# A change to a kernel

A Trainium2 kernel in raw Bass. Each change is traced through the code before it is run; then its result is given, and at the end why.

## The inputs

From the reference program:

~~~python
D_MODEL = 1024
BATCH = 1
SEQ = 256
DEPTH = 2
N_MEM = 256
D_FF = 2816
EPS = 1e-6
GLA_HEADS = 4
GLA_DK = D_MODEL // 2 // GLA_HEADS
GLA_DV = D_MODEL // GLA_HEADS
GLA_GATE_RANK = 16
GLA_GATE_TAU = 16.0
GLA_CHUNK = 64
MLA_HEADS = 8
MLA_Q_RANK = 384
MLA_KV_RANK = 256
MLA_NOPE = 128
MLA_ROPE = 64
MLA_DV = 128
ROPE_BASE = 10000.0
Q_BLOCK = 128
MEM_HEADS = 4
MEM_DH = 128
MEM_Q_WIDTH = MEM_HEADS * MEM_DH
MIX_WIDTH = D_MODEL + MEM_Q_WIDTH
GLA_WIDTHS = (GLA_HEADS * GLA_DK, GLA_HEADS * GLA_DK, GLA_HEADS * GLA_DV,
              GLA_GATE_RANK, GLA_HEADS * GLA_DV, MEM_Q_WIDTH)
GLA_IN = sum(GLA_WIDTHS)
GLA_SPLITS = tuple(int(c) for c in np.cumsum(GLA_WIDTHS)[:-1])
MLA_WIDTHS = (MLA_Q_RANK, MLA_KV_RANK, MLA_ROPE, MEM_Q_WIDTH)
MLA_IN = sum(MLA_WIDTHS)
MLA_SPLITS = tuple(int(c) for c in np.cumsum(MLA_WIDTHS)[:-1])
N_GLA = (DEPTH + 1) // 2
N_MLA = DEPTH // 2
DEPTH_2 = 1
D_MIX = D_MODEL
D_LRU = D_MIX // 2
LRU_HEADS = 8
CONV_WIDTH = 4
LRU_C = 8.0
def setup_inputs(seed=0):
    out = dict(first_inputs(seed))
    for name, value in second_inputs(seed + 1).items():
        if name != "x":
            out[name + "_2"] = value
    return out
def setup_inputs(seed=0):
    import zlib
    import numpy as np
    out = dict(_drawn_inputs(seed))
    spreads = {}
    factors = {'ffn1_norm': 3.083,
     'ffn2_norm': 3.936,
     'mem_norm': 7.709,
     'memq_norm': 8.0,
     'memk_norm': 8.0,
     'gla_out_norm': 4.093,
     'mla_q_norm': 8.0,
     'mla_kv_norm': 8.0,
     'mla_qn_norm': 8.0,
     'mla_qr_norm': 8.0,
     'mla_kn_norm': 8.0,
     'mla_kr_norm': 8.0,
     'norm1_g_2': 4.01,
     'conv_b_2': 3.542,
     'lru_ba_f_2': 29.041,
     'lru_bx_f_2': 27.014,
     'lru_ba_b_2': 33.028,
     'lru_bx_b_2': 21.443,
     'norm2_g_2': 4.974,
     'normf_g_2': 22.856}
    for name, (base, spread) in spreads.items():
        noise = np.random.default_rng([zlib.crc32(name.encode()), seed]).standard_normal(out[name].shape)
        drawn = base * np.exp(spread * noise) if base else spread * noise
        out[name] = __import__('jax').numpy.asarray(drawn.astype(out[name].dtype))
    for name, factor in factors.items():
        out[name] = (out[name] * factor).astype(out[name].dtype)
    return out
~~~

## The kernel

This version passes the check below. Parts that the changes do not touch are left out, as marked.

~~~python
from contextlib import ExitStack
import concourse.bass as bass
from concourse import mybir
import numpy as np
ALU = mybir.AluOpType
ACT = mybir.ActivationFunctionType
AX = mybir.AxisListType
F32 = mybir.dt.float32
F32R = mybir.dt.float32r
BF16 = mybir.dt.bfloat16
I32 = mybir.dt.int32
P = 128
D = 1024
KD = D // P
T = 256
TT = T // P
FF = 2816
EPS = 1e-6
HALF = 512
CW = 256
NCH = FF // CW
N_EVEN, N_ODD = (NCH + 1) // 2, NCH // 2
NFFN = 4
GH, GDK, GDV, GRANK, GC = 4, 128, 256, 16, 64
# ... lines 25 to 34 left out
NE, CAP, FE = 16, 32, 2048
# ... lines 36 to 39 left out
SLOT = 2048
# ... lines 41 to 44 left out
def _pack(names):
    at = 0
# ... lines 47 to 85 left out
def fourier_constants():
# ... lines 87 to 90 left out
    scale = 1.0 / np.sqrt(T * P)
# ... lines 92 to 94 left out
def program(nc, A, out):
    ctx = ExitStack()
    with ctx:
        def sem(name):
            return ctx.enter_context(nc.semaphore(name))
        def place(name, n):
            at = -(-nc.sbuf_base // 32) * 32
            return ctx.enter_context(nc.sbuf_tensor(name, [P, n], F32)), at
        ARENA = 18328
        bulk, bulk_at = place("bulk", 10 * SLOT + ARENA)
        keep, keep_at = place("keep", 52736 - 10 * SLOT - ARENA)
# ... lines 106 to 109 left out
        def words(n):
            at = top[0]
# ... lines 112 to 114 left out
        xT = words(KD * T).rearrange("p (k t) -> p k t", k=KD)
        xn = words(TT * D).rearrange("p (t d) -> p t d", t=TT)
        xnT = words(KD * T).rearrange("p (k t) -> p k t", k=KD)
        ffnbuf = words(4 * 2 * CW)
        gate_sb = ffnbuf[:, 0:4 * CW].rearrange("p (b j t) -> p b j t", b=2, j=2)
        hid = ffnbuf[:, 4 * CW:8 * CW].rearrange("p (b j t) -> p b j t", b=2, j=2)
        memhat = words(KD * T).rearrange("p (k t) -> p k t", k=KD)
        memT = words(KD * T).rearrange("p (k t) -> p k t", k=KD)
# ... lines 123 to 134 left out
        xs = sq.rearrange("p (k t) -> p k t", k=KD)
        up_sb = sq[:, 2 * T:4 * T].rearrange("p (j t) -> p j t", j=2)
        rcol = small[:, 28:30]
        rounded = {}
        def hi(ap):
            n = 1
            for d in ap.shape[1:]:
                n *= d
            at = (bulk_at if ap.tensor.name == bulk.name else keep_at) + 4 * ap.offset
            key = (at, n)
            if key not in rounded:
                rounded[key] = nc.alloc_sbuf_tensor_at(f"part{at}", [P, n], F32R, offset=at)
# ... lines 147 to 152 stand in the diff
            return vec[:, base + i:base + i + 1]
        ps = ctx.enter_context(nc.psum_tensor("ps", [P, 8, HALF], F32))
        def bank(b):
            return ps[:, b, :]
        ybank = ps[:, 4:8, :].rearrange("p (t h) n -> p t h n", t=TT)
        def yT(k):
            return ps[:, 4 + k // 2, (k % 2) * T:(k % 2 + 1) * T]
# ... lines 160 to 190 left out
        gu_used = sem("gu_used")
        dn_used = sem("dn_used")
        gu_hi = sem("gu_hi")
# ... lines 194 to 200 stand in the diff
        hid_hi = sem("hid_hi")
        hid_ready = sem("hid_ready")
        y_done = sem("y_done")
# ... lines 204 to 220 left out
        sum_done = sem("sum_done")
# ... lines 222 to 306 left out
        def out_of(name):
            _, _, eng, n = where[name]
            return (act_out if eng == "act" else dve_out), n
        def tbank(name):
            return bank(where[name][1])
# ... lines 312 to 458 left out
        def mix_slot_free(eng, n):
# ... lines 460 to 466 left out
            L = what[-1]
# ... lines 468 to 483 left out
        for key in mix_slots[:-len(WOUT2)] + LATE + mix_slots[-len(WOUT2):]:
# ... lines 485 to 488 left out
            if what in ("wout0", "wout1"):
                L = int(what[-1])
# ... lines 491 to 531 left out
        def flat(ap):
            return ap.rearrange("p a b -> p (a b)")
        def v3(off, a, b):
# ... lines 535 to 540 stand in the diff
        catT = v3(0, CAT, T)
        catT_hi = v3(3072, CAT, T)
        memH = v3(15376, KD, T)
# ... lines 544 to 549 left out
        pp = memT.rearrange("p k t -> p (k t)").rearrange("p (b t m) -> p b t m", b=4, t=TT)
# ... lines 551 to 554 left out
        alow_w = view(17664, KD * GRANK).rearrange("p (k c) -> p k c", k=KD)
        alow_hi = view(18048, KD * GRANK).rearrange("p (k c) -> p k c", k=KD)
# ... lines 557 to 601 left out
        def after(eng, used, f, c):
            if isinstance(c, int) and c < 2 and f != 2:
                if f:
                    eng.wait_ge(used, NCH * f)
            else:
                eng.wait_ge(used, NCH * f + c - 1)
# ... lines 608 to 617 left out
        def _(sp):
            def w8(w, c0, n):
                return w.rearrange("(k p) n -> p k n", p=P)[:, :, c0:c0 + n]
            def gu_loads(f, c, b):
                L, second = f // 2, f % 2
                wg, wu = [A[f"ffn{second + 1}_w_{n}"][L] for n in ("gate", "up")]
                after(sp, gu_used, f, c)
                if f % 2 and isinstance(c, int) and c == 1:
                    sp.wait_ge(wout_used, (3, CAT // 2 + 3)[f // 2])
                for i, w in enumerate((wg, wu)):
                    src = w.rearrange("(k p) n -> p k n", p=P)[:, :, bass.ds(c * CW, CW)]
                    landing = gate0_loaded if isinstance(c, int) and f == c == i == 0 else gu_ready[b]
                    sp.dma_start(slot(3 * b + i).rearrange("p (k n) -> p k n", k=KD), src).then_inc(landing, 16)
            def dn_load(f, c, b):
                wd = A[f"ffn{f % 2 + 1}_w_down"][f // 2]
                after(sp, dn_used, f, c)
                if f % 2 and isinstance(c, int) and c == 1:
# ... lines 635 to 643 stand in the diff
                    gu_loads(0, 0, p)
                    sp.dma_start(cst[:, P:NCONST], A["const"][:, P:NCONST]).then_inc(const_loaded, 16)
                    sp.dma_start(alow_w, A["vecs"][:, NVA + NVB:NVEC].rearrange("p (k c) -> p k c", k=KD)).then_inc(alow_loaded, 16)
                    gu_loads(0, 1, 1 - p)
                    dn_load(0, 0, p)
# ... lines 649 to 660 stand in the diff
                    what, i = key
                    if what == "none":
                        continue
# ... lines 664 to 666 left out
                    if what.startswith("memkv"):
                        dst, src = s.rearrange("p (k n) -> p k n", k=KD), w8(A["mem_w_kv"][int(what[-1])], i * CW, CW)
                    elif what == "gla":
                        dst, src = s.rearrange("p (k n) -> p k n", k=KD), w8(A["gla_w_in"][0], i, CW)
                    elif what == "mla":
                        dst, src = s.rearrange("p (k n) -> p k n", k=KD)[:, :, 0:i[1]], w8(A["mla_w_in"][0], i[0], i[1])
# ... lines 673 to 675 left out
                    elif what == "uq":
# ... lines 677 to 680 left out
                        for dst, c, width in parts[:-1]:
                            src = w8(A["mla_w_uq"][0], i * 384 + c, width)
                            sp.dma_start(dst, src).then_inc(mix_ready[n % MIX_SLOTS], 16)
                        dst, c, width = parts[-1]
                        src = w8(A["mla_w_uq"][0], i * 384 + c, width)
                    elif what == "ukv":
                        dst = s.rearrange("p (k n) -> p k n", k=2)
                        src = w8(A["mla_w_ukv"][0], i * D, D)
                    elif what == "win2":
                        dst, src = s.rearrange("p (k n) -> p k n", k=KD), w8(A["w_in_2"], i * CW, CW)
                    elif what == "wout2":
                        dst = s.rearrange("p (j n) -> p j n", j=2)
                        src = A["w_out_2"].rearrange("(c j p) n -> c p j n", p=P, j=2)[i]
                    else:
                        dst = s.rearrange("p (j n) -> p j n", j=2)
                        src = A["w_out"][int(what[-1])].rearrange("(c j p) n -> c p j n", p=P, j=2)[i]
                    sp.dma_start(dst, src).then_inc(mix_ready[n % MIX_SLOTS], 16)
# ... lines 698 to 716 left out
            sp.wait_ge(gu_used, NFFN * NCH)
# ... lines 718 to 720 left out
            sp.wait_ge(dn_used, NFFN * NCH)
# ... lines 722 to 748 left out
            for h, landing in ((0, moe_ready[wide_of(47)]), (1, moe_last)):
                dst = wide(wide_of(47)).rearrange("p (b n) -> p b n", b=4)[:, :, h * HALF:(h + 1) * HALF]
                sp.dma_start(dst, w[:, :, h * HALF:(h + 1) * HALF]).then_inc(landing, 16)
# ... lines 752 to 757 left out
        GAINS = [("ffn1", 0), ("mix", 0), ("ffn2", 0), ("ffn1", 8), ("mix", 8), ("ffn2", 8), ("norm1", 0), ("norm2", 0)]
# ... lines 759 to 815 left out
        def _(pe):
# ... lines 817 to 821 left out
            def fed(n, b):
                pe.wait_ge(xnT_dve, 4 * n + b + 1)
            def mean_square(n, to):
                pe.wait_ge(sum_done, n + 1)
                return pe.matmul(to[:, 0:T], mean, sq[:, 0:T], start=True, stop=True)
            def zero_y():
                for b in range(4, 8):
                    pe.matmul(bank(b), zero_bf[0:1, 0:P], zero_bf[0:1, :], start=True, stop=False,
                              skip_group_check=True)
            def ffn(f):
                n, p = (0, 2, 3, 5)[f], PAR[f]
                q = 1 - p
# ... lines 834 to 852 stand in the diff
                        if m == 0 and i == 1:
                            pe.wait_ge(gu_hi, 2)
                        if m == 2:
                            pe.wait_ge(gu_split, i + 1)
                        for k in range(KD):
                            if m == i == 0 and k == KD // 2:
                                pe.wait_ge(gu_hi, 1)
                            if m == i == 0 and k % 2 == 0:
                                pe.wait_ge(xnT_act, k // 2 + 1)
                            if m == 1 and i == 0 and k % 2 == 0:
# ... lines 863 to 887 stand in the diff
                    w_l, w_h = [hi(s).rearrange("p (j n) -> p j n", j=2) for s in (slot(3 * b + 2), w_hi(f, b, 2))]
                    for d in range(KD):
                        for j in range(2):
                            wl, wh = [w[:, j, d * P:(d + 1) * P] for w in (w_l, w_h)]
                            h_h, h_l = hi(hid)[:, b, j, :], hi(hid_lo)[:, b, j, :]
                            for m, (w_, h_) in enumerate(((wh, h_h), (wh, h_l), (wl, h_h))):
                                ins = pe.matmul(yT(d), w_, h_, start=(first and d % 2 == j == m == 0),
                                                stop=(last and j == 1 and m == 2), skip_group_check=True)
# ... lines 896 to 899 left out
                def first_mean():
                    pe.wait_ge(const_loaded, 16)
                    mean_square(0, bank(4)).then_inc(rsum_done, 1)
# ... lines 903 to 928 left out
                    ins = pe.matmul(tbank(name)[:, 0:T], w[:, k, c0:c0 + P], src[:, k, :],
                                    start=(k == 0), stop=(k == kn - 1))
                return ins
# ... lines 932 to 938 stand in the diff
                    w_h, w_l = w[0][:, k, c0:c0 + P], w[1][:, k, c0:c0 + P]
                    pe.matmul(y, w_h, src[0][:, k, :], start=(k == 0), stop=False)
                    pe.matmul(y, w_h, src[1][:, k, :], start=False, stop=False)
                    ins = pe.matmul(y, w_l, src[0][:, k, :], start=False, stop=(k == KD - 1))
                return ins
            def rows_split(name, w, src, t):
                y = tbank(name)[:, 0:CW]
                for k in range(KD):
                    x_h, x_l = [part[:, k, t * P:(t + 1) * P] for part in src]
                    pe.matmul(y, x_h, w[0][:, k, :], start=(k == 0), stop=False)
                    pe.matmul(y, x_h, w[1][:, k, :], start=False, stop=False)
# ... lines 950 to 964 left out
            def piece(name):
                _, sq, _, vals, m, _ = pieces[piece_no[name]]
# ... lines 967 to 976 left out
            def head_turn(kind, h):
                tag, n, causal_, _, _, before = kind
# ... lines 979 to 987 left out
            def head_values(kind, values, h):
                tag, n, causal_, _, _, before = kind
                begin(f"{tag}.pv{h}")
                pe.wait_ge(*out_of(f"{tag}.tr{h}"))
                for mt in range(TT):
                    q0 = P if causal_ and mt else 0
                    ins = pe.matmul(tbank(f"{tag}.pv{h}")[:, q0:T], values[:, mt, h * P:(h + 1) * P],
                                    pT[:, h % 2, mt * T + q0:(mt + 1) * T], start=(mt == 0), stop=(mt == 1),
                                    skip_group_check=True)
# ... lines 997 to 1062 left out
            fed(1, 3)
            for w, c0 in (("q", 0), ("k", 512)):
                for h in range(GH):
                    wt = weights(("gla", c0 + (h // 2) * CW))
                    begin(f"{w}{h}")
                    end(turned_split(f"{w}{h}", wt, (h % 2) * P, XNT))
# ... lines 1069 to 1076 stand in the diff
            pe.wait_ge(*out_of("al"))
            for h in range(GH):
                begin(f"la{h}")
                end(pe.matmul(tbank(f"la{h}")[:, 0:T], alpha_w[0:GRANK, h * GDK:(h + 1) * GDK], al_T[0:GRANK, :],
                              start=True, stop=True))
            for w, c0 in (("v", 1024), ("r", 2064)):
                for s in range(4):
                    wt = weights(("gla", c0 + s * CW))
                    for t in range(TT):
                        begin(f"{w}{s}{t}")
                        end(rows_split(f"{w}{s}{t}", wt, XNT, t))
# ... lines 1088 to 1244 left out
            for k in range(KD):
                if k % 2 == 0:
                    fed(6, k // 2)
                for i in range(CT):
                    w_h, w_l = [part[:, k, (i % 2) * P:(i % 2 + 1) * P] for part in wl[i // 2]]
# ... lines 1250 to 1280 left out
            for i in range(CT):
                begin(f"fb{i}")
                pe.wait_ge(*out_of(f"fa{i}1"))
                for cs in range(2):
                    for t in range(TT):
                        at = 2 * P + (2 * cs + t) * T
# ... lines 1287 to 1291 left out
            def logits(b):
                pe.wait_ge(x_ready, 4 * 7 + b + 1)
                for k in (2 * b, 2 * b + 1):
                    g = k % 4 * CAP
                    pe.matmul(tbank("lo")[g:g + CAP, 0:T], rw[:, k, :], xT[:, k, :], start=(k < 4), stop=False,
                              skip_group_check=True)
# ... lines 1298 to 1346 left out
            for i, (t, m, of) in enumerate(((0, tri, 0), (1, ones, 0), (1, tri, 1))):
                ins = pe.matmul(tbank("cum")[:, t * NE:(t + 1) * NE], m, mask[:, of, :], start=(i == 0), stop=(i != 1),
                                skip_group_check=True)
# ... lines 1350 to 1353 left out
            def gather(e, pieces=range(KD), first=False):
                pe.wait_ge(onehot_ready, e + 1)
                for k in pieces:
                    for t in range(TT):
                        b = bank(2) if first and k >= 2 else bank(1)
                        ins = pe.matmul(b[:, T + k * CAP:T + (k + 1) * CAP], xn[:, t, k * P:(k + 1) * P], S1[:, t, :],
                                        start=(t == 0 and k in (0, 2 if first else 0)), stop=(t == TT - 1),
                                        skip_group_check=True)
# ... lines 1362 to 1365 left out
            def combine(e, h, tiles=range(TT)):
                pe.wait_ge((eo_act, eo_dve)[h], e + 1)
                for t in tiles:
                    ins = pe.matmul(ybank[:, t, h, :], pe_T[:, t, :], eout[:, h, :], start=False, stop=False,
                                    skip_group_check=True)
                    ins.then_inc(y_done if h == 0 or t == 0 else cmb_done, 1)
            def expert(e, n0, q, first=False, third=False):
                def landed_wide(i):
                    n = n0 + i
                    pe.wait_ge(moe_ready[wide_of(n)], 16 * load_turn(n) + (36 // RING * 16 * q if q is not None else 0))
# ... lines 1376 to 1440 left out
            with pe.Fori(0, 5) as q:
                for r in range(3):
                    expert(3 * q + 1 + r, 12 + 12 * r, q, first=(r == 0), third=(r == 2))
        @block.scalar
        def _(act):
# ... lines 1446 to 1450 left out
            def feed(n, late=True):
                gname, g0 = GAINS[n]
                for b in range(4):
# ... lines 1454 to 1460 stand in the diff
                act.activation(sq[:, b * 2 * T:(b + 1) * 2 * T], flat(xT[:, 2 * b:2 * b + 2, :]),
                               ACT.Square).then_inc(nsq_done, 1)
            def root(of):
                act.activation(rrow, of, ACT.Sqrt, bias=epsc).then_inc(r_root, 1)
            def feed_normed(n):
                gname, g0 = GAINS[n]
# ... lines 1467 to 1473 stand in the diff
                after(act, gu_used, f, c)
                for i in range(2):
                    act.activation(hi(w_hi(f, b, i)), slot(3 * b + i), ACT.Copy).then_inc(gu_hi, 1)
            def split_dn(f, c, b):
                dn_landed(act, f, c, b)
                after(act, dn_used, f, c)
                act.activation(hi(w_hi(f, b, 2)), slot(3 * b + 2), ACT.Copy).then_inc(dn_hi, 1)
            def split_mix(key):
                n = split_no[key]
                mslot_landed(act, key)
                if key in (("memkv0", 2), ("memkv1", 2)):
                    act.wait_ge(dn_used, (NCH, 3 * NCH)[key[0] == "memkv1"] - 1)
                if hi_before[n] is not None:
                    mix_slot_free(act, hi_before[n])
                act.activation(hi(mix_hi_part(key)), mslot(key), ACT.Copy).then_inc(mix_hi, 1)
            def split_ahead(key):
                after_next = SPLIT_AFTER.get(key)
                if after_next is not None:
                    split_mix(after_next)
            def split_cat(L, first, last):
                for s in WOUT[L][first:last]:
                    act.activation(hi(catT_hi)[:, 2 * s:2 * s + 2, :], catT[:, 2 * s:2 * s + 2, :],
                                   ACT.Copy).then_inc(cat_hi, 1)
# ... lines 1497 to 1503 stand in the diff
                    act.activation(small[:, 251:252], epsc, ACT.Sqrt)
                    act.wait_ge(mem_loaded, 16)
                    for t in range(TT):
                        act.activation(memT[:, 4 * t:4 * t + 4, :], mem_rows[:, t, :], ACT.Square,
                                       accum_out=small[:, 18 + t:19 + t]).then_inc(mem_ssq, 1)
                act.wait_ge(rsum_done, f + 1)
                root(bank(4)[:, 0:T])
                if f == 0:
# ... lines 1512 to 1517 stand in the diff
                        for b_ in range(4):
# ... lines 1519 to 1524 stand in the diff
                chunk(1, q)
                with act.Fori(1, N_ODD - 1) as i:
                    chunk(2 * i, p)
                    chunk(2 * i + 1, q)
# ... lines 1529 to 1537 stand in the diff
                if where[name][2] != "act":
                    return
                act.wait_ge(tile_done, done(name))
                src = tbank(name)[:, 0:T] if src is None else src
                act.activation(dst, src, func, **kw).then_inc(act_out, 1)
# ... lines 1543 to 1555 left out
            def piece_squares(name):
                i = piece_no[name]
                _, sq, _, vals, _, _ = pieces[i]
# ... lines 1559 to 1564 left out
            def piece_log(name):
                i = piece_no[name]
                _, _, rs, vals, _, inv = pieces[i]
# ... lines 1568 to 1571 left out
            def piece_root(name):
                _, _, rs, vals, _, _ = pieces[piece_no[name]]
                n = vals[0][0].shape[-1]
                act.wait_ge(*out_of(name))
                act.activation(rs[:, 0:n], rs[:, 0:n], ACT.Exp, scale=-0.5).then_inc(rs_done, 1)
# ... lines 1577 to 1586 left out
            def head_exp(kind, i):
                tag, n, causal_, _, at, before = kind
# ... lines 1589 to 1594 left out
            def head_copy(kind, h):
                tag, n, causal_, _, at, before = kind
                act.wait_ge(tile_done, done(f"{tag}.tr{h}"))
                bk = tbank(f"{tag}.tr{h}")
                if causal_:
                    act.activation(pT[:, h % 2, 0:T], bk[:, 0:T], ACT.Copy)
                    act.activation(pT[:, h % 2, 3 * P:4 * P], bk[:, 3 * P:4 * P], ACT.Copy).then_inc(act_out, 1)
                else:
                    act.activation(pT[:, h % 2, :], bk, ACT.Copy).then_inc(act_out, 1)
# ... lines 1604 to 1618 left out
            act.activation(small[0:1, 250:251], zero_bf[0:1, 0:1], ACT.Copy)
            act.wait_ge(vec_loaded, 16)
            gname, g0 = GAINS[0]
            for b in range(4):
                if b == 3:
                    act.wait_ge(gate0_loaded, 16)
# ... lines 1625 to 1631 stand in the diff
            for b in range(4):
                squares(b)
            ffn(0)
            feed(1, late=False)
            act.wait_ge(alow_loaded, 16)
            act.activation(hi(alow_hi), alow_w, ACT.Copy).then_inc(alow_high, 1)
            act.dma_start(alpha_w[0:GRANK, :], A["gla_w_alpha"][0]).then_inc(alpha_loaded, 16)
            act.dma_start(gout, A["gla_out_norm"][0].partition_broadcast(P)).then_inc(gout_loaded, 16)
            mem_kv(0, 1)
            for w, c0, dst in (("q", 0, q_T), ("k", 512, k_T)):
# ... lines 1642 to 1654 left out
            act.activation(small[:, 20:28], lam8, ACT.Exp, scale=-1.0).then_inc(lam_exp, 1)
# ... lines 1656 to 1658 left out
            act.activation(qi, bcum, ACT.Exp, scale=1.0 / TAU).then_inc(g_exp, 1)
            act.activation(qe, gt1, ACT.Exp, scale=1.0 / TAU).then_inc(g_exp, 1)
            act.activation(ke, gt1, ACT.Exp, scale=-1.0 / TAU).then_inc(g_exp, 1)
            act.wait_ge(g_diff, 3)
            act.activation(kdec, kdec, ACT.Exp, scale=1.0 / TAU).then_inc(g_exp, 1)
# ... lines 1664 to 1693 left out
            def gla_root():
                act.wait_ge(go_ssq, TT * GH)
                act.activation(small[:, 32:40], small[:, 32:40], ACT.Sqrt, bias=epsc, scale=1.0 / GDV).then_inc(go_ssq, 1)
# ... lines 1697 to 1821 left out
            def lru_root(dr):
                b_ = lru_bufs(dr)[3]
                act.wait_ge(l_m2, dr + 1)
                act.activation(b_, b_, ACT.Sqrt, scale=-1.0).then_inc(l_root, 1)
# ... lines 1826 to 1836 left out
            for h in range(2):
                act.wait_ge(lru_full, h + 1)
                act.activation(hi(mixH)[:, 2 * h:2 * h + 2, :], lru_bufs(0)[0][:, 2 * h:2 * h + 2, :], ACT.Copy).then_inc(lru_high, 1)
# ... lines 1840 to 1847 left out
            for i in range(4):
                by_k = xn[:, i // 2, :].rearrange("t (k c) -> t k c", k=KD)[:, :, (i % 2) * P // 2:(i % 2 + 1) * P // 2]
                evac(f"xr{i}", by_k, tbank(f"xr{i}").rearrange("t (c k) -> t k c", k=KD),
                     scale=rcol[:, i // 2:i // 2 + 1])
            def expert(e, first):
                act.wait_ge(moe_used, 12 * e + 4)
                act.activation(esilu, bank(0), ACT.Silu).then_inc(es_done, 1)
                act.wait_ge(tr_done, 2 * e + 1)
                act.activation(ehT, bank(0), ACT.Copy).then_inc(hT_ready, 1)
# ... lines 1857 to 1859 left out
                act.activation(eout[:, 0, :], bank(2), ACT.Copy).then_inc(eo_act, 1)
# ... lines 1861 to 1864 left out
            for n, (h, t) in enumerate((h, t) for h in range(2) for t in range(TT)):
# ... lines 1866 to 1868 left out
                if h:
# ... lines 1870 to 1872 left out
                    act.activation(ssq, ssq, ACT.Sqrt, bias=small[:, 16 + t:17 + t], scale=1.0 / D).then_inc(root_done, 1)
            for t in range(TT):
                act.wait_ge(z_done, t + 1)
                act.wait_ge(r_done, NFFN + 3 + t)
                act.activation(xn[:, t, 0:HALF], xn[:, t, 0:HALF], ACT.Copy, scale=small[:, 18 + t:19 + t]).then_inc(out_act, 1)
        @block.vector
        def _(dve):
# ... lines 1880 to 1882 left out
                ins.then_inc(dve_chain, 1)
                dve.wait_ge(dve_chain, chain[0])
            def low(n, b, of):
# ... lines 1886 to 1893 stand in the diff
                if n == 0:
                    dve.wait_ge(x_turned, b + 1)
                    dve.tensor_copy(xs_, y_).then_inc(x_ready, 1)
                else:
                    dve.wait_ge(*y_waits(n)[b])
                    dve.scalar_tensor_tensor(out=xs_, in0=y_, scalar=factor, in1=xs_, op0=ALU.mult,
                                             op1=ALU.add).then_inc(x_ready, 1)
# ... lines 1901 to 1917 left out
            def split_gu(f, c, b):
                for i in range(2):
                    dve.wait_ge(gu_hi, (c + NCH * f) * 2 + i + 1)
                    dve.tensor_tensor(hi(slot(3 * b + i)), slot(3 * b + i), as32(w_hi(f, b, i)), ALU.subtract).then_inc(gu_split, 1)
            def split_dn(f, c, b):
                dve.wait_ge(dn_hi, c + NCH * f + 1)
                dve.tensor_tensor(hi(slot(3 * b + 2)), slot(3 * b + 2), as32(w_hi(f, b, 2)), ALU.subtract).then_inc(dn_split, 1)
            def split_mix(key):
                dve.wait_ge(mix_hi, split_no[key] + 1)
                dve.tensor_tensor(hi(mslot(key)), mslot(key), as32(mix_hi_part(key)), ALU.subtract).then_inc(mix_split, 1)
# ... lines 1928 to 1931 left out
            def split_cat(L, first, last):
                for n in range(first, last):
# ... lines 1934 to 1936 left out
                    dve.tensor_tensor(hi(catT)[:, 2 * s:2 * s + 2, :], c, as32(catT_hi)[:, 2 * s:2 * s + 2, :],
                                      ALU.subtract).then_inc(cat_split, 1)
            def lambdas():
# ... lines 1940 to 1945 left out
                link(dve.tensor_scalar(pl, s2, 1.0 / 17, 1.0 / 15, ALU.mult, ALU.add))
                for n in (13, 11, 9, 7, 5, 3, 1):
                    link(dve.tensor_tensor(pl, pl, s2, ALU.mult))
                    link(dve.tensor_scalar(pl, pl, 1.0 / n, None, ALU.add))
                link(dve.tensor_tensor(pl, pl, s_, ALU.mult))
                link(dve.tensor_scalar(pl, pl, -2.0, None, ALU.mult))
                link(dve.scalar_tensor_tensor(out=pl, in0=vec[:, NVA + 16:NVA + 24], scalar=0.0, in1=pl, op0=ALU.min,
                                              op1=ALU.add))
                dve.tensor_scalar(lam8, pl, LRU_C, None, ALU.mult).then_inc(lam_done, 1)
# ... lines 1955 to 1961 stand in the diff
                    mem_rows_normed()
# ... lines 1963 to 1972 stand in the diff
                    dve.wait_ge(hid_full, c + NCH * f + 1)
                    dve.tensor_copy(hi(hid)[:, b], gate_sb[:, b]).then_inc(hid_hi, 1)
                    dve.wait_ge(hid_hi, c + NCH * f + 1)
                    dve.tensor_tensor(hi(hid_lo)[:, b], gate_sb[:, b], as32(hid)[:, b], ALU.subtract).then_inc(hid_ready, 1)
                    if isinstance(c, int) and f == c == 0:
                        for b_ in range(4):
# ... lines 1979 to 1984 stand in the diff
                chunk(1, q)
                if f == 3:
                    lambdas()
                with dve.Fori(1, N_ODD - 1) as i:
                    chunk(2 * i, p)
                    chunk(2 * i + 1, q)
# ... lines 1991 to 1999 stand in the diff
                dve.wait_ge(mem_ssq, 3)
                link(dve.reciprocal(small[:, 18:20], small[:, 18:20]))
# ... lines 2002 to 2004 left out
            def evac(name, dst, src=None):
# ... lines 2006 to 2008 left out
                dve.tensor_copy(dst, tbank(name)[:, 0:T] if src is None else src).then_inc(dve_out, 1)
# ... lines 2010 to 2020 left out
            def norm_pieces(names):
                for name in names:
                    i = piece_no[name]
                    _, _, rs, vals, _, _ = pieces[i]
# ... lines 2025 to 2029 left out
            def head_max(kind, i):
                tag, n, causal_, cat0, at, before = kind
                bk = tbank(f"{tag}.sc{i}")
                dve.wait_ge(tile_done, done(f"{tag}.sc{i}"))
                if causal_:
# ... lines 2035 to 2037 left out
                    dve.tensor_reduce(stat(at, i, 0)[:, 1:2], bk[:, T:2 * T], AX.X, ALU.max, negate=True).then_inc(mx_done, 1)
# ... lines 2039 to 2041 left out
            def head_norm(kind, h):
                tag, n, causal_, cat0, at, before = kind
# ... lines 2044 to 2066 left out
            dve.tensor_copy(hi(w_hi(0, 0, 0))[:, 0:SLOT // 2], slot(0)[:, 0:SLOT // 2]).then_inc(gate0_half, 1)
# ... lines 2068 to 2076 left out
            dve.tensor_tensor(hi(alow_w), alow_w, as32(alow_hi), ALU.subtract).then_inc(alow_split, 1)
# ... lines 2078 to 2085 left out
            for h in range(GH):
                name = f"la{h}"
                if where[name][2] == "dve":
                    dve.wait_ge(tile_done, done(name))
                    dve.tensor_scalar(gt1[:, h, :], tbank(name)[:, 0:T], vcol("gla_b", h), None,
                                      ALU.add).then_inc(dve_out, 1)
# ... lines 2092 to 2098 left out
            dve.tensor_tensor(f1.rearrange("p (c s) -> p c s", s=GC), cv,
                              cv[:, :, GC // 2 - 1:GC // 2].broadcast_to([P, GH * T // GC, GC]),
                              ALU.subtract).then_inc(g_diff, 2)
            dve.tensor_tensor(flat(kdec).rearrange("p (c s) -> p c s", s=GC),
                              cv[:, :, GC - 1:GC].broadcast_to([P, GH * T // GC, GC]), cv,
                              ALU.subtract).then_inc(g_diff, 1)
# ... lines 2105 to 2110 left out
            scale = float(GDK) ** -0.5
# ... lines 2112 to 2137 left out
            def states(n):
                for hp in range(2):
                    name = f"u{n}{hp}"
                    dve.wait_ge(tile_done, done(name))
                    if n == 0:
                        dve.wait_ge(dn_used, NCH)
# ... lines 2144 to 2207 left out
            def squares(name):
                i = piece_no[name]
                _, sq_, _, vals, _, _ = pieces[i]
# ... lines 2211 to 2389 left out
            both = tbank("ls")[:, 0:TT * (NE + 1)].rearrange("p (t e) -> p t e", t=TT)
# ... lines 2391 to 2401 left out
            w_, src = work[0:NE, :], tbank("aft")[0:NE, 0:T]
# ... lines 2403 to 2474 left out
        def _(pool):
# ... lines 2476 to 2602 left out
~~~

## The check

Each version is built for the chip and then run in the instruction-level simulator with its race detector on. The run must end, and the outputs must be finite and agree with the reference within bounds. A version can fail by a data race, a semaphore race, a deadlock, NaN or inf, wrong values, a read of memory that it has not written, or a refusal by the build. The simulator fills memory that was never written with NaN and refuses most reads of bytes that still belong to an earlier tile. The race detector takes semaphore waits and drains, with what follows from them, as order. Queue order serves between TensorE's matmuls and transposes, except in the row-tile case below; on another engine it does not order a compute instruction's write after an earlier compute instruction's read, whatever the distance. It also counts as data races, when nothing orders them, two engines on one PSUM bank and 32-partition quadrant, reads included; two matmuls from different row tiles of one tiling mode into one bank and quadrant; and two Pool instructions in which different Q7 cores both read or both write the same 16 partitions, the cores being counted from each operand's start partition. A wait on an engine's compute instruction covers its earlier compute instructions. Most reads of SBUF or PSUM bytes last written under another tensor's name are refused, padding included.

## Change 1, to the kernel above

~~~diff
--- before.py
+++ after.py
@@ -147,6 +147,12 @@
             return bass.AP(rounded[key], 0, [[n, P]] + [list(d) for d in ap.ap[1:]])
         def as32(ap):
             return hi(ap).bitcast(F32)
+        def pair(first, second):
+            at, to = [(bulk_at if ap.tensor.name == bulk.name else keep_at) + 4 * ap.offset for ap in (first, second)]
+            k, n = first.shape[1:]
+            low, size = min(at, to), abs(to - at) // 4 + k * n
+            both = nc.alloc_sbuf_tensor_at(f"pair{low}_{size}", [P, size], F32R, offset=low)
+            return bass.AP(both, (at - low) // 4, [[size, P], [n, k], [(to - at) // 4, 2], [1, n]])
         zero_bf = ctx.enter_context(nc.sbuf_tensor("zero_bf", [1, HALF], BF16))
         def vcol(name, i=0):
             base = VROW[name] + (NVA if name in ("ba_f", "bx_f", "lam_f", "ba_b", "bx_b", "lam_b") else 0)
@@ -194,7 +200,11 @@
         dn_hi = sem("dn_hi")
         gu_split = sem("gu_split")
         dn_split = sem("dn_split")
+        gate_full = sem("gate_full")
+        low_out = sem("low_out")
+        gate_free = sem("gate_free")
         ga_done = sem("ga_done")
+        up_done = sem("up_done")
         gu_free = sem("gu_free")
         gate_done = sem("gate_done")
         hid_full = sem("hid_full")
@@ -535,6 +545,8 @@
             return view(off, a * b).rearrange("p (a b) -> p a b", a=a)
         xT_lo = v3(6160, KD, T)
         hid_lo = view(8208, 4 * CW).rearrange("p (b j t) -> p b j t", b=2, j=2)
+        x_pair = pair(xnT, xT_lo)
+        x_high, x_low = x_pair[:, :, 0, :], x_pair[:, :, 1, :]
         PAR = (0, 0, 1, 1)
         def w_hi(f, b, i):
             return view((9232, 0)[1 - b if f == 3 else b] + i * SLOT, SLOT)
@@ -635,9 +647,6 @@
                     sp.wait_ge(wout_used, (CAT // 2, CAT)[f // 2])
                 src = wd.rearrange("(j p) n -> p j n", p=P)[:, bass.ds(c * 2, 2), :]
                 sp.dma_start(slot(3 * b + 2).rearrange("p (j n) -> p j n", j=2), src).then_inc(dn_ready[b], 16)
-            def ffn_chunk(f, c, b):
-                gu_loads(f, c, b)
-                dn_load(f, c, b)
             def ffn_loads(f):
                 p = PAR[f]
                 if f == 0:
@@ -649,12 +658,23 @@
                     sp.dma_start(mem_rows, A["mem"][0].rearrange("(t p) d -> p t d", p=P)).then_inc(mem_loaded, 16)
                     dn_load(0, 1, 1 - p)
                 else:
-                    ffn_chunk(f, 0, p)
-                    ffn_chunk(f, 1, 1 - p)
+                    if f != 2:
+                        gu_loads(f, 0, p)
+                        dn_load(f, 0, p)
+                        gu_loads(f, 1, 1 - p)
+                    else:
+                        gu_loads(f, 1, 1 - p)
+                        dn_load(f, 0, p)
+                    dn_load(f, 1, 1 - p)
+                gu_loads(f, 2, p)
                 with sp.Fori(1, N_ODD) as i:
-                    ffn_chunk(f, 2 * i, p)
-                    ffn_chunk(f, 2 * i + 1, 1 - p)
-                ffn_chunk(f, NCH - 1, p)
+                    gu_loads(f, 2 * i + 1, 1 - p)
+                    dn_load(f, 2 * i, p)
+                    gu_loads(f, 2 * i + 2, p)
+                    dn_load(f, 2 * i + 1, 1 - p)
+                if f == 1:
+                    gu_loads(2, 0, PAR[2])
+                dn_load(f, NCH - 1, p)
             def mix_loads(n0, n1):
                 for n in range(n0, n1):
                     key = mix_slots[n]
@@ -834,19 +854,29 @@
                 def terms(b, i, j, k):
                     w_l, w_h = [hi(s).rearrange("p (k n) -> p k n", k=KD) for s in (slot(3 * b + i), w_hi(f, b, i))]
                     w_l, w_h = [w[:, k, j * P:(j + 1) * P] for w in (w_l, w_h)]
-                    return (w_h, hi(xnT)[:, k, :]), (w_h, hi(xT_lo)[:, k, :]), (w_l, hi(xnT)[:, k, :])
+                    return (w_h, x_high[:, k, :]), (w_h, x_low[:, k, :]), (w_l, x_high[:, k, :])
+                def product(b, i, j, k):
+                    (w_h, _), _, (w_l, x_h) = terms(b, i, j, k)
+                    y = bank(2 * i + j)
+                    pe.matmul(y, w_h, x_pair[:, k], start=(k == 0), stop=False, skip_group_check=True)
+                    return pe.matmul(y[:, T:2 * T], w_l, x_h, start=False, stop=(k == KD - 1), skip_group_check=True)
                 def gate_up_first(b):
                     if f:
                         pe.wait_ge(gu_split, NCH * f * 2 + 2)
-                    for k in range(KD if f else 0):
+                    for k in range(KD - 2 if f else 0):
                         if k % 2 == 0:
                             fed(n, k // 2)
-                        for j in range(2):
-                            for i in range(2):
-                                y = ps[:, 2 * b + j, i * T:(i + 1) * T]
-                                for m, (w_, x_) in enumerate(terms(b, i, j, k)):
-                                    ins = pe.matmul(y, w_, x_, start=(k == i == m == 0), stop=(k == KD - 1 and m == 2),
-                                                    skip_group_check=True)
+                        for i in range(2):
+                            for j in range(2):
+                                product(b, i, j, k)
+                    if f:
+                        fed(n, KD // 2 - 1)
+                        for i in range(2):
+                            for j in range(2):
+                                for k in (KD - 2, KD - 1):
+                                    ins = product(b, i, j, k)
+                            if i == 0:
+                                ins.then_inc(gate_full, 1)
                     for m, i in () if f else ((0, 0), (1, 0), (0, 1), (1, 1), (2, 0), (2, 1)):
                         if m == i == 0:
                             pe.wait_ge(gate0_half, 1)
@@ -863,25 +893,23 @@
                                 fed(n, k // 2)
                             for j in range(2):
                                 w_, x_ = terms(b, i, j, k)[m]
-                                ins = pe.matmul(ps[:, 2 * b + j, i * T:(i + 1) * T], w_, x_, start=(k == i == m == 0),
-                                                stop=(k == KD - 1 and m == 2), skip_group_check=True)
+                                ins = pe.matmul(bank(2 * i + j)[:, min(m, 1) * T:(min(m, 1) + 1) * T], w_, x_,
+                                                start=(k == m == 0), stop=(k == KD - 1 and m == 2), skip_group_check=True)
+                        if m == 2 and i == 0:
+                            ins.then_inc(gate_full, 1)
                     ins.then_inc(gu_used, 1)
                     if f:
                         mean_square(n, bank(4)).then_inc(rsum_done, 1)
                 def gate_up(c, b, between=None):
-                    if not (isinstance(c, int) and c < 2):
-                        pe.wait_ge(gu_free, NCH * f + c - 1)
-                    for j in range(2):
-                        for i in range(2):
-                            if j == 0:
-                                pe.wait_ge(gu_split, (c + NCH * f) * 2 + i + 1)
-                            y = ps[:, 2 * b + j, i * T:(i + 1) * T]
+                    for i in range(2):
+                        pe.wait_ge((gate_free, gu_free)[i], NCH * f + c)
+                        pe.wait_ge(gu_split, (c + NCH * f) * 2 + i + 1)
+                        for j in range(2):
                             for k in range(KD):
-                                for m, (w_, x_) in enumerate(terms(b, i, j, k)):
-                                    ins = pe.matmul(y, w_, x_, start=(k == m == 0), stop=(k == KD - 1 and m == 2))
-                            if between is not None and i == 0:
-                                between[j]()
-                    ins.then_inc(gu_used, 1)
+                                ins = product(b, i, j, k)
+                            if between is not None and j == 0:
+                                between[i]()
+                        ins.then_inc((gate_full, gu_used)[i], 1)
                 def down(c, b, first=False, last=False):
                     pe.wait_ge(dn_split, c + NCH * f + 1)
                     pe.wait_ge(hid_ready, c + NCH * f + 1)
@@ -932,7 +960,7 @@
             def weights(key, k=KD):
                 pe.wait_ge(mix_split, split_no[key] + 1)
                 return [hi(s).rearrange("p (k n) -> p k n", k=k) for s in (mix_hi_part(key), mslot(key))]
-            XNT, MEM = (hi(xnT), hi(xT_lo)), (hi(memH), hi(memT))
+            XNT, MEM = (x_high, x_low), (hi(memH), hi(memT))
             def turned_split(name, w, c0, src):
                 y = tbank(name)[:, 0:T]
                 for k in range(KD):
@@ -1069,8 +1097,8 @@
             begin("al")
             pe.wait_ge(alow_split, 1)
             for k in range(KD):
-                for m, (w_, x_) in enumerate(((alow_hi, xnT), (alow_hi, xT_lo), (alow_w, xnT))):
-                    ins = pe.matmul(tbank("al")[0:GRANK, 0:T], hi(w_)[:, k, :], hi(x_)[:, k, :], start=(k == m == 0),
+                for m, (w_, x_) in enumerate(((alow_hi, x_high), (alow_hi, x_low), (alow_w, x_high))):
+                    ins = pe.matmul(tbank("al")[0:GRANK, 0:T], hi(w_)[:, k, :], x_[:, k, :], start=(k == m == 0),
                                     stop=(k == KD - 1 and m == 2))
             end(ins)
             pe.wait_ge(alpha_loaded, 16)
@@ -1454,7 +1482,7 @@
                     act.wait_ge(x_ready, 4 * n + b + 1)
                     if late:
                         for k in (2 * b, 2 * b + 1):
-                            ins = act.activation(hi(xnT)[:, k, :], xT[:, k, :], ACT.Copy, scale=vcol(gname, g0 + k))
+                            ins = act.activation(x_high[:, k, :], xT[:, k, :], ACT.Copy, scale=vcol(gname, g0 + k))
                         ins.then_inc(xnT_act, 1)
                     squares(b)
             def squares(b):
@@ -1467,7 +1495,7 @@
                 for b in range(4):
                     act.wait_ge(xs_done, 4 * (1, 4).index(n) + b + 1)
                     for k in (2 * b, 2 * b + 1):
-                        ins = act.activation(hi(xnT)[:, k, :], xs[:, k, :], ACT.Copy, scale=vcol(gname, g0 + k))
+                        ins = act.activation(x_high[:, k, :], xs[:, k, :], ACT.Copy, scale=vcol(gname, g0 + k))
                     ins.then_inc(xnT_act, 1)
             def split_gu(f, c, b):
                 gu_landed(act, f, c, b)
@@ -1497,7 +1525,20 @@
             def ffn(f):
                 p = PAR[f]
                 q = 1 - p
+                def low_half(c, i, dst):
+                    act.wait_ge((gate_full, gu_used)[i], c + NCH * f + 1)
+                    act.activation(dst, ps[:, 2 * i:2 * i + 2, T:2 * T], ACT.Copy).then_inc(low_out, 1)
+                def low_halves(c, b):
+                    if not (isinstance(c, int) and f == 0 and c < 2):
+                        act.wait_ge(hid_ready, c + NCH * f - 1)
+                    low_half(c, 0, gate_sb[:, b])
+                    if not (isinstance(c, int) and f == c == 0):
+                        act.wait_ge(hid_full, c + NCH * f)
+                    if isinstance(c, int) and c == 0:
+                        act.wait_ge(sum_done, (0, 2, 3, 5)[f] + 1)
+                    low_half(c, 1, up_sb)
                 split_gu(f, 1, q)
+                low_halves(0, p)
                 split_dn(f, 0, p)
                 if f == 0:
                     act.wait_ge(const_loaded, 16)
@@ -1512,6 +1553,8 @@
                     act.wait_ge(mem_ssq, 2)
                     act.activation(small[:, 18:20], small[:, 18:20], ACT.Sqrt, bias=epsc, scale=1.0 / D).then_inc(mem_ssq, 1)
                 def chunk(c, b, gu=True, dn=True):
+                    if not (isinstance(c, int) and c == 0):
+                        low_halves(c, b)
                     act.wait_ge(ga_done, c + NCH * f + 1)
                     act.activation(gate_sb[:, b], gate_sb[:, b], ACT.Silu).then_inc(gate_done, 1)
                     if isinstance(c, int) and f == c == 0:
@@ -1519,6 +1562,8 @@
                             evac(f"mh{b_}", memhat[:, 2 * b_:2 * b_ + 2, :], tbank(f"mh{b_}"))
                     if gu:
                         split_gu(f, c + 2, b)
+                    elif f == 1 and dn:
+                        split_gu(2, 0, b)
                     if dn:
                         split_dn(f, c + 1, 1 - b)
                 chunk(0, p)
@@ -1529,9 +1574,7 @@
                 chunk(NCH - 3, p)
                 chunk(NCH - 2, q, gu=False)
                 chunk(NCH - 1, p, gu=False, dn=False)
-                if f == 1:
-                    split_gu(2, 0, q)
-                else:
+                if f != 1:
                     for i in range(2):
                         split_mix((("memkv0", None, "memkv1", "win2")[f], i))
             def evac(name, dst, src=None, func=ACT.Copy, **kw):
@@ -1625,7 +1668,7 @@
                     act.activation(hi(w_hi(0, 0, 0))[:, SLOT // 2:SLOT], slot(0)[:, SLOT // 2:SLOT], ACT.Copy).then_inc(gu_hi, 1)
                 act.wait_ge(x_ready, b + 1)
                 for k in (2 * b, 2 * b + 1):
-                    ins = act.activation(hi(xnT)[:, k, :], xT[:, k, :], ACT.Copy, scale=vcol(gname, g0 + k))
+                    ins = act.activation(x_high[:, k, :], xT[:, k, :], ACT.Copy, scale=vcol(gname, g0 + k))
                 ins.then_inc(xnT_act, 1)
             gu_landed(act, 0, 0, 0)
             act.activation(hi(w_hi(0, 0, 1)), slot(1), ACT.Copy).then_inc(gu_hi, 1)
@@ -1886,8 +1929,8 @@
                 gname, g0 = GAINS[n]
                 dve.wait_ge(xnT_act, 4 * n + b + 1)
                 for k in (2 * b, 2 * b + 1):
-                    ins = dve.scalar_tensor_tensor(out=hi(xT_lo)[:, k, :], in0=of[:, k, :], scalar=vcol(gname, g0 + k),
-                                                   in1=as32(xnT)[:, k, :], op0=ALU.mult, op1=ALU.subtract)
+                    ins = dve.scalar_tensor_tensor(out=x_low[:, k, :], in0=of[:, k, :], scalar=vcol(gname, g0 + k),
+                                                   in1=x_high.bitcast(F32)[:, k, :], op0=ALU.mult, op1=ALU.subtract)
                 ins.then_inc(xnT_dve, 1)
             def take(n, b, factor):
                 xs_, y_ = xT[:, 2 * b:2 * b + 2, :], ps[:, 4 + b, :].rearrange("p (k t) -> p k t", k=2)
@@ -1955,7 +1998,15 @@
             def ffn(f):
                 n, p = (0, 2, 3, 5)[f], PAR[f]
                 q = 1 - p
+                def gate_sum(c, b):
+                    dve.wait_ge(low_out, 2 * (c + NCH * f) + 1)
+                    dve.tensor_tensor(gate_sb[:, b], ps[:, 0:2, 0:T], gate_sb[:, b], ALU.add).then_inc(gate_free, 1)
+                def up_sum(c):
+                    dve.wait_ge(low_out, 2 * (c + NCH * f) + 2)
+                    dve.tensor_tensor(up_sb, ps[:, 2:4, 0:T], up_sb, ALU.add).then_inc(gu_free, 1)
                 split_gu(f, 1, q)
+                gate_sum(0, p)
+                up_sum(0)
                 split_dn(f, 0, p)
                 inverse(n).then_inc(r_done, 1)
                 if f == 0:
@@ -1963,10 +2014,16 @@
                 dve.wait_ge(r_done, f + 1)
                 def chunk(c, b, gu=True, dn=True):
                     r2 = rrow.unsqueeze(1).broadcast_to([P, 2, T])
-                    dve.wait_ge(gu_used, c + NCH * f + 1)
-                    dve.tensor_tensor(gate_sb[:, b], ps[:, 2 * b:2 * b + 2, 0:T], r2, ALU.mult).then_inc(ga_done, 1)
-                    dve.tensor_tensor(up_sb, ps[:, 2 * b:2 * b + 2, T:2 * T], r2, ALU.mult).then_inc(gu_free, 1)
+                    begun = isinstance(c, int) and c == 0
+                    if not begun:
+                        gate_sum(c, b)
+                    dve.wait_ge(gate_free, c + NCH * f + 1)
+                    dve.tensor_tensor(gate_sb[:, b], gate_sb[:, b], r2, ALU.mult).then_inc(ga_done, 1)
+                    if not begun:
+                        up_sum(c)
                     dve.wait_ge(gu_free, c + NCH * f + 1)
+                    dve.tensor_tensor(up_sb, up_sb, r2, ALU.mult).then_inc(up_done, 1)
+                    dve.wait_ge(up_done, c + NCH * f + 1)
                     dve.wait_ge(gate_done, c + NCH * f + 1)
                     dve.tensor_tensor(gate_sb[:, b], gate_sb[:, b], up_sb, ALU.mult).then_inc(hid_full, 1)
                     after(dve, dn_used, f, c)
@@ -1979,6 +2036,8 @@
                             evac(f"mh{b_}", memhat[:, 2 * b_:2 * b_ + 2, :], tbank(f"mh{b_}"))
                     if gu:
                         split_gu(f, c + 2, b)
+                    elif f == 1 and dn:
+                        split_gu(2, 0, b)
                     if dn:
                         split_dn(f, c + 1, 1 - b)
                 chunk(0, p)
@@ -1991,9 +2050,7 @@
                 chunk(NCH - 3, p)
                 chunk(NCH - 2, q, gu=False)
                 chunk(NCH - 1, p, gu=False, dn=False)
-                if f == 1:
-                    split_gu(2, 0, q)
-                else:
+                if f != 1:
                     for i in range(2):
                         split_mix((("memkv0", None, "memkv1", "win2")[f], i))
             def mem_rows_normed():
~~~

### Trace

1. Hunks in order.
- `pair` lays one F32R tensor `pair{low}_{size}` over two areas; AP `[[size,P],[n,k],[(to-at)//4,2],[1,n]]`.
- New semaphores `gate_full`, `low_out`, `gate_free`, `up_done`.
- `x_pair` over `xnT` and `xT_lo`; `x_high`, `x_low` are its halves.
- SP: `ffn_chunk` is gone; gate/up loads run one chunk ahead of down loads, and `gu_loads(2, 0, PAR[2])` moves into f=1.
- PE: `product` writes 512 columns of `bank(2 * i + j)` and adds the low weight term in columns 256:512. Banks 0,1 are gate and 2,3 up; there is no b double buffer.
- `XNT`, `al`, `feed`, `feed_normed`, the first x loop and `low` use the new names.
- ACT: `low_halves` copies columns T:2T of the banks to `gate_sb[:, b]` and `up_sb`.
- DVE: `gate_sum`, `up_sum`, then scaling by `r2` in SBUF.
- Both: `split_gu(2, 0, b)` moves into chunk 9 of f=1.

2. Is the pair operand legal? The `words` areas total 12288 for xT, xn, xnT, ffnbuf, memhat and memT, against a keep of 52736 - 38808 = 13928 words, so they are consistent with keep. xnT then starts near word 38808 + 4096 = 42904. `view` is left out; offsets up to 18176 fit ARENA 18328, which suggests a base behind the ten slots, so xT_lo is near 26640. The step is then about -16264 elements. The Trainium skill's SBUF page gives a 16-bit step field that fails at 32768; this fits. If views started at bulk word 0 the step would be near -36744, but the slots occupy ten SLOTs as well, so that reading is unlikely. Dim 0 steps `size`, the row of the new tensor; later dims stay inside the row (offset 16264 + 7*256 + 255 = 18311 = size - 1). `x_pair[:, k]` is 2 x 256 = 512 moving columns, the matmul maximum, and the output is one 2 KiB bank. The matmul receives `[P, 2, 256]` against a `[P, 512]` output: equal counts, different rank. The Trainium skill does not say that ranks must match.

3. Who writes bytes under the pair name? High halves: `feed`, `feed_normed` and the first loop write `x_high`. Low halves: `low` writes `x_low` and reads `x_high.bitcast(F32)`. Readers: `product`, `terms`, `XNT`, `al`. No printed `hi(xnT)` or `hi(xT_lo)` remains in these paths. The matmul lines of the `fed(6, k // 2)` loop are left out; nothing printed shows an old name there.

4. Does the accumulation hold? `product` k=0 has start on all 512 columns of its own bank: bits clear, then set. The low-weight term has start=False on T:2T and adds. Columns 0:T hold hh, T:2T hold hl+lh, and their sum equals the old three terms. In the f=0 path, m=0,k=0 starts and writes 0:T only; m=1 then finds clear bits in T:2T and overwrites at k=0; m=2 uses `min(m, 1)`=1 and adds. Each (i,j) has its own bank, so no start clears another group's bits. For f>0, k=0..5 run first, then `fed(n, 3)` and k=6,7. All eight k are covered and stop is at k=7.

5. PSUM bank order. Chunk 0: PE increments `gate_full` to NCH*f+1 after both gate banks. ACT reads banks 0,1 after that; DVE waits `low_out` 2*(c+NCH*f)+1 before reading the same banks; PE's next gate product waits `gate_free` >= NCH*f+c. That chain orders PE, ACT and DVE. For up: `gu_used`, `low_out` +2, `gu_free` >= NCH*f+c. At f=0,c=1 both waits need 1, met by the prologue sums. While ACT reads banks 0,1 PE writes 2,3: different banks. Each DVE add has a single PSUM input.

6. Does `gate_up_first` for f>0 lack a wait on banks 0-3? It waits `fed(n, 0)`. For f=2, DVE's `low` comes after its chunk 10 of f=1, which waited on ACT's `low_out`; both readers are covered. For f=1 and 3, `take` waits on y, whose inputs came from the banks' evacuations. After an FFN, down(10) waits `hid_ready` NCH*f+11, which follows the last sums, so later bank users on PE are covered.

7. SBUF reuse. `gate_sb[:, b]`: ACT for chunk c waits `hid_ready` >= NCH*f+c-1, which is chunk c-2, the previous user of b. At f=1,c=0 the previous chunk on b=0 is chunk 10, needing 11, while the wait gives 10. Is that a race? ACT also waits `gate_full` 12, which PE gives after `fed(2, ...)`, itself after DVE's chunk 10. Closed. `up_sb`: ACT waits `hid_full` >= c+NCH*f, so the preceding multiply is done. At c=0, `up_sb` is sq[:, 2T:4T]; `sum_done` n+1 is awaited, so the squares have been summed, and PE's mean reads only sq[:, 0:T]. Closed.

8. DVE neighbours. `gate_sum` increments `gate_free` and the r2 multiply waits c+NCH*f+1. `up_sum` then `gu_free` waited, multiply, `up_done` waited, then `gate_done`, then gate*up. Every same-engine read after write has a wait. ACT's Silu waits `ga_done`.

9. Deadlock, first trips. ACT: split_gu(f,1), low_halves(0), split_dn(0), root. DVE: split_gu(f,1), gate_sum(0), up_sum(0), split_dn(0), inverse. PE: first, then gate_up(1), whose i=0 needs gate_sum(0), i.e. ACT's first low half; i=1 needs up_sum(0), i.e. `sum_done`. The producer of `sum_done` is left out; it follows `nsq_done`, incremented before ffn(0). If `between[0]` is `first_mean`, it runs after i=0,j=0 and needs only const and sum, so inverse is not in a cycle. Chunk 1: ACT's up copy needs hid_full 1, from DVE chunk 0, which needs Silu(0), already issued. No cycle. Middle trip c=4 (f=0): the gate copy needs hid_ready 3, gate_full 5; PE's gate_up(4) needs gate_free 4, from DVE chunk 3. Last, c=10: the same with 10 and 11.

10. SP. gu 2, then i=1..4: gu 3,5,7,9; dn 2,4,6,8; gu 4,6,8,10; dn 3,5,7,9; then dn 10. All are present once. gu(4) waits gu_used 3 (f=0), i.e. gate_up(2), needing DVE chunk 1's gate_sum; that does not need dn 3. dn(2) waits dn_used 1, down(0), already loaded. At f=1, gu(2,0) waits gu_used 21 = gate_up(9), needing no dn 10. Per-buffer order is kept: b=1 gets 1,3,5,7,9 then (2,0).

11. Early split of (2,0): called in chunk 9 with b=1 = PAR[2]. `after` gives 22+0-1 = 21, releasing the slot and `w_hi` at view(0). gu_hi runs to 44 for (1,10) in chunk 8, then 45,46. DVE waits exactly those. The old trailing call is removed on both engines, so counts stay single.

12. Weighing. No fault is established. The riskiest new access is the ACT write of `gate_sb`/`up_sb` before the root, closed by `act.wait_ge(sum_done, (0, 2, 3, 5)[f] + 1)` and `gate_full`. What stays open is the builder's acceptance of the negative-step, two-block moving operand, then a read under an old name in left-out lines. The forecast is a pass.

Verdict before the run: it passes the check (chance of passing: 77 in 100).

### Result

The version passed the check. It also gave the right result on a Trainium2 chip.

## Why change 1 passed

A near version read memory that it had not written, or went out of bounds:

~~~text
RuntimeError: Attempt to read data for sbuf tensor pair123072_18312_49 (id: 9) accessed memory that's potentially conflicting with
  - part188128_801 (line 146, 
~~~

From that version to this one (the hunks that bear on the fault; 3 others are left out):

~~~diff
--- before.py
+++ after.py
@@ -547,4 +547,5 @@
         hid_lo = view(8208, 4 * CW).rearrange("p (b j t) -> p b j t", b=2, j=2)
         x_pair = pair(xnT, xT_lo)
+        x_high, x_low = x_pair[:, :, 0, :], x_pair[:, :, 1, :]
         PAR = (0, 0, 1, 1)
         def w_hi(f, b, i):
@@ -1482,5 +1483,5 @@
                     if late:
                         for k in (2 * b, 2 * b + 1):
-                            ins = act.activation(hi(xnT)[:, k, :], xT[:, k, :], ACT.Copy, scale=vcol(gname, g0 + k))
+                            ins = act.activation(x_high[:, k, :], xT[:, k, :], ACT.Copy, scale=vcol(gname, g0 + k))
                         ins.then_inc(xnT_act, 1)
                     squares(b)
@@ -1495,5 +1496,5 @@
                     act.wait_ge(xs_done, 4 * (1, 4).index(n) + b + 1)
                     for k in (2 * b, 2 * b + 1):
-                        ins = act.activation(hi(xnT)[:, k, :], xs[:, k, :], ACT.Copy, scale=vcol(gname, g0 + k))
+                        ins = act.activation(x_high[:, k, :], xs[:, k, :], ACT.Copy, scale=vcol(gname, g0 + k))
                     ins.then_inc(xnT_act, 1)
             def split_gu(f, c, b):
@@ -1668,5 +1669,5 @@
                 act.wait_ge(x_ready, b + 1)
                 for k in (2 * b, 2 * b + 1):
-                    ins = act.activation(hi(xnT)[:, k, :], xT[:, k, :], ACT.Copy, scale=vcol(gname, g0 + k))
+                    ins = act.activation(x_high[:, k, :], xT[:, k, :], ACT.Copy, scale=vcol(gname, g0 + k))
                 ins.then_inc(xnT_act, 1)
             gu_landed(act, 0, 0, 0)
@@ -1929,6 +1930,6 @@
                 dve.wait_ge(xnT_act, 4 * n + b + 1)
                 for k in (2 * b, 2 * b + 1):
-                    ins = dve.scalar_tensor_tensor(out=hi(xT_lo)[:, k, :], in0=of[:, k, :], scalar=vcol(gname, g0 + k),
-                                                   in1=as32(xnT)[:, k, :], op0=ALU.mult, op1=ALU.subtract)
+                    ins = dve.scalar_tensor_tensor(out=x_low[:, k, :], in0=of[:, k, :], scalar=vcol(gname, g0 + k),
+                                                   in1=x_high.bitcast(F32)[:, k, :], op0=ALU.mult, op1=ALU.subtract)
                 ins.then_inc(xnT_dve, 1)
             def take(n, b, factor):
~~~

The change lets one matmul stream the high and low halves of x through one tensor, `x_pair`, laid over `xnT` and `xT_lo`. It could most easily have broken on the rule, given by the check's text and shown by the message, that most reads of bytes last written under another tensor's name are refused. The line that keeps it right is `x_high, x_low = x_pair[:, :, 0, :], x_pair[:, :, 1, :]`. The printed ACT writes of the high half (`feed`, `feed_normed`, the first x loop), the DVE `low` and the printed readers all go through `x_pair` or these two views of it.

The near version wrote through `hi(xnT)` and `hi(xT_lo)`, while `product` read `x_pair[:, k]`. Its message names the pair: reader `pair123072_18312_49`, conflicting tensor `part188128_801`. 123072 / 4 = 30768 and 188128 / 4 = 47032. They differ by 16264 words, and 16264 + 2048 = 18312, the pair's size. So `part188128` is the `hi` name of `xnT`. The first such read is likely in `gate_up(1)`, since f=0's first chunk reads through `terms`, under the old names there. The addresses were the same, so the rule broken is about names. The values and the order of the near version on a chip are not run.

The trace in hindsight. The forecast was right, and step 3 decided it: it lists the writers and readers under the pair's name. Step 2 is false in two places: "near word 42904" should be 47032, and "near 26640" should be 30768, both 4128 words low. Their difference, 16264, and the row bound 18311 are right. The counts in steps 5, 7, 9, 10 and 11 recount correctly. Steps 3, 6 and 9 leaned in part on left-out lines: the `fed(6, k // 2)` loop, the y waits, the producer of `sum_done` and the use of `first_mean`. The pass settles the open doubt of steps 2 and 12: build, simulator and chip accept the negative-step, two-block moving operand against a flat 512-column output.

To carry over. When a change lays a new tensor name over existing SBUF areas for a combined read, check that every writer of the data that this read takes, and every other reader of that data, moves to views of that name, since this checker refuses most reads of bytes last written under a different name, even at equal addresses.
